# Modulation-sum reduction moved from the Vector to the Scalar engine, x loaded by column quarters, and wider PSUM rotation for attention outputs

A Trainium2 kernel in raw Bass, reviewed for correctness before it was run.

## The reference

~~~python
import jax, jax.numpy as jnp
from jax import lax
import numpy as np
D_MODEL = 2048
BATCH = 1
SEQ = 256
DEPTH = 2
N_MIXERS = 2
N_HEADS = 16
HEAD_DIM = D_MODEL // N_HEADS
D_FF = 4 * D_MODEL
CONV_WIDTH = 3
Q_BLOCK = 128
N_ATTN_LAYERS = (DEPTH + 1) // 2
N_CONV_LAYERS = DEPTH // 2
N_MOD = 6
DEEPNORM_ALPHA = (2.0 * DEPTH) ** 0.25
DEEPNORM_BETA = (8.0 * DEPTH) ** -0.25
LN_EPS = 1e-5
MOD_INIT_SCALE = 0.1
kernel_name = "hybrid_stickbreak_shortconv_deepnorm_adaln"
def layer_norm(x, g, b):
    xf = x.astype(jnp.float32)
    mu = jnp.mean(xf, axis=-1, keepdims=True)
    xc = xf - mu
    var = jnp.mean(xc * xc, axis=-1, keepdims=True)
    y = xc * lax.rsqrt(var + LN_EPS)
    return (y * g.astype(jnp.float32) + b.astype(jnp.float32)).astype(x.dtype)
def stick_breaking_attention(h, w_qkv, w_o):
    bsz, seq, _ = h.shape
    qkv = h @ w_qkv
    q, k, v = jnp.split(qkv, 3, axis=-1)
    q = q.reshape(bsz, seq, N_HEADS, HEAD_DIM)
    k = k.reshape(bsz, seq, N_HEADS, HEAD_DIM)
    v = v.reshape(bsz, seq, N_HEADS, HEAD_DIM)
    scale = HEAD_DIM ** -0.5
    outs = []
    for blk in range(seq // Q_BLOCK):
        start = blk * Q_BLOCK
        end = start + Q_BLOCK
        qb = q[:, start:end].astype(jnp.float32)
        kb = k[:, :end].astype(jnp.float32)
        vb = v[:, :end].astype(jnp.float32)
        z = jnp.einsum('bqhd,bkhd->bhqk', qb, kb) * scale
        t_idx = start + jnp.arange(Q_BLOCK)[:, None]
        s_idx = jnp.arange(end)[None, :]
        causal = s_idx < t_idx
        log_beta = jax.nn.log_sigmoid(z)
        log_1m = jnp.where(causal, jax.nn.log_sigmoid(-z), 0.0)
        log_stick = lax.cumsum(log_1m, axis=3, reverse=True) - log_1m
        a = jnp.where(causal, jnp.exp(log_beta + log_stick), 0.0)
        outs.append(jnp.einsum('bhqk,bkhd->bqhd', a, vb))
    o = jnp.concatenate(outs, axis=1).reshape(bsz, seq, D_MODEL).astype(h.dtype)
    return o @ w_o
def short_conv_mixer(h, w_in, conv_w, conv_b, w_out):
    bcu = h @ w_in
    b_gate, c_gate, u = jnp.split(bcu, 3, axis=-1)
    gated = c_gate * u
    y = lax.conv_general_dilated(
        gated, conv_w[:, None, :].astype(gated.dtype),
        window_strides=(1,), padding=[(CONV_WIDTH - 1, 0)],
        dimension_numbers=('NWC', 'WIO', 'NWC'),
        feature_group_count=D_MODEL) + conv_b
    return (b_gate * y) @ w_out
def sq_relu_mlp(h, w1, b1, w2, b2):
    return jnp.square(jax.nn.relu(h @ w1 + b1)) @ w2 + b2
def setup_inputs(seed: int = 0) -> dict:
    key = jax.random.key(seed)
    ks = jax.random.split(key, 20)
    d, f = D_MODEL, D_FF
    nrm = jax.random.normal
    x = nrm(ks[0], (BATCH, SEQ, d), jnp.float32)
    c = nrm(ks[1], (BATCH, d), jnp.float32)
    mod_w = nrm(ks[2], (DEPTH, d, N_MOD * d), jnp.float32) * (d ** -0.5) * MOD_INIT_SCALE
    mod_b = nrm(ks[3], (DEPTH, N_MOD * d), jnp.float32) * 0.01
    ln_g = 1.0 + 0.02 * nrm(ks[4], (DEPTH, 2, d), jnp.float32)
    ln_b = 0.02 * nrm(ks[5], (DEPTH, 2, d), jnp.float32)
    v_col_scale = jnp.concatenate([jnp.ones((2 * d,), jnp.float32),
                                   jnp.full((d,), DEEPNORM_BETA, jnp.float32)])
    attn_w_qkv = nrm(ks[6], (N_ATTN_LAYERS, d, 3 * d), jnp.float32) * (d ** -0.5) * v_col_scale
    attn_w_o = nrm(ks[7], (N_ATTN_LAYERS, d, d), jnp.float32) * (d ** -0.5) * DEEPNORM_BETA
    conv_w_in = nrm(ks[8], (N_CONV_LAYERS, d, 3 * d), jnp.float32) * (d ** -0.5)
    conv_w = nrm(ks[9], (N_CONV_LAYERS, CONV_WIDTH, d), jnp.float32) * (CONV_WIDTH ** -0.5)
    conv_b = nrm(ks[10], (N_CONV_LAYERS, d), jnp.float32) * 0.01
    conv_w_out = nrm(ks[11], (N_CONV_LAYERS, d, d), jnp.float32) * (d ** -0.5) * DEEPNORM_BETA
    mlp_w1 = nrm(ks[12], (DEPTH, d, f), jnp.float32) * (d ** -0.5) * DEEPNORM_BETA
    mlp_b1 = nrm(ks[13], (DEPTH, f), jnp.float32) * 0.01
    mlp_w2 = nrm(ks[14], (DEPTH, f, d), jnp.float32) * (f ** -0.5) * DEEPNORM_BETA
    mlp_b2 = nrm(ks[15], (DEPTH, d), jnp.float32) * 0.01
    return {"x": x, "c": c, "mod_w": mod_w, "mod_b": mod_b, "ln_g": ln_g, "ln_b": ln_b,
            "attn_w_qkv": attn_w_qkv, "attn_w_o": attn_w_o,
            "conv_w_in": conv_w_in, "conv_w": conv_w, "conv_b": conv_b, "conv_w_out": conv_w_out,
            "mlp_w1": mlp_w1, "mlp_b1": mlp_b1, "mlp_w2": mlp_w2, "mlp_b2": mlp_b2}
def reference(x, c, mod_w, mod_b, ln_g, ln_b, attn_w_qkv, attn_w_o,
              conv_w_in, conv_w, conv_b, conv_w_out, mlp_w1, mlp_b1, mlp_w2, mlp_b2):
    cond = jax.nn.silu(c)
    for i in range(DEPTH):
        mod = (cond @ mod_w[i] + mod_b[i])[:, None, :]
        sh_m, sc_m, g_m, sh_f, sc_f, g_f = jnp.split(mod, N_MOD, axis=-1)
        h = x * (1.0 + sc_m) + sh_m
        if i % N_MIXERS == 0:
            j = i // N_MIXERS
            y = stick_breaking_attention(h, attn_w_qkv[j], attn_w_o[j])
        else:
            j = i // N_MIXERS
            y = short_conv_mixer(h, conv_w_in[j], conv_w[j], conv_b[j], conv_w_out[j])
        x = layer_norm(DEEPNORM_ALPHA * x + (1.0 + g_m) * y, ln_g[i, 0], ln_b[i, 0])
        h = x * (1.0 + sc_f) + sh_f
        y = sq_relu_mlp(h, mlp_w1[i], mlp_b1[i], mlp_w2[i], mlp_b2[i])
        x = layer_norm(DEEPNORM_ALPHA * x + (1.0 + g_f) * y, ln_g[i, 1], ln_b[i, 1])
    return x
_drawn_inputs = setup_inputs
def setup_inputs(seed=0):
    import zlib
    import numpy as np
    out = dict(_drawn_inputs(seed))
    spreads = {}
    factors = {'mod_b': 5.646, 'conv_b': 8.0, 'mlp_b1': 8.0, 'mlp_b2': 5.372}
    for name, (base, spread) in spreads.items():
        noise = np.random.default_rng([zlib.crc32(name.encode()), seed]).standard_normal(out[name].shape)
        drawn = base * np.exp(spread * noise) if base else spread * noise
        out[name] = __import__('jax').numpy.asarray(drawn.astype(out[name].dtype))
    for name, factor in factors.items():
        out[name] = (out[name] * factor).astype(out[name].dtype)
    return out
~~~

## The kernel before

This version passed the check below.

Parts that the change does not touch are left out, as marked.

~~~python
from contextlib import ExitStack
import numpy as np
import concourse.bass as bass
from concourse import mybir
F32 = mybir.dt.float32
F32R = mybir.dt.float32r
ALU = mybir.AluOpType
ACT = mybir.ActivationFunctionType
P = 128
CREDIT_RAW = 8
CREDIT_SPLIT = 4
CREDIT_BANKS = 2
CREDIT_STAGE = 2
SHIFT_M, SCALE_M, GATE_M, SHIFT_F, SCALE_F, GATE_F = range(6)
UNITS = 6
def build_trunk(nc, x, c, mod_w, mod_b, ln_g, ln_b, attn_w_qkv, attn_w_o,
                conv_w_in, conv_w, conv_b, conv_w_out, mlp_w1, mlp_b1, mlp_w2, mlp_b2, out):
    _, T, D = x.shape
    DEPTH = mod_w.shape[0]
    FF = mlp_w1.shape[2]
    KT = D // P
    TT = T // P
    HEADS = KT
    GC = 512
    GT = GC // P
    NCH = 8
    CK = KT // NCH
    NG = D // GC
    FC = FF // D
    SLOTS = 4
    SPARES = 2
    HELD = SLOTS + SPARES
    ALPHA = (2.0 * DEPTH) ** 0.25
    EPS = 1e-5
    ZSCALE = float(P) ** -0.5
    LNS = 2 * DEPTH
    assert DEPTH == 2 and T == 2 * P and KT == 16 and conv_w.shape[1] == 3
    W_O = 3 * NG
    W_MLP = [W_O + NG, 0]
    W_CIN = W_MLP[0] + 2 * NG * FC
    W_COUT = W_CIN + 3 * NG
    W_MLP[1] = W_COUT + NG
    W_END = W_MLP[1] + 2 * NG * FC
    W_TAIL = [W_O, W_CIN - NG, W_COUT, W_END - NG]
    N_CHUNKS = W_END * NCH
    S_CONV = NG * FC
    S_MLP = [0, S_CONV + 2 * NG]
    U_MLP = [0, NG * FC + 3 * NG]
    U_CIN = NG * FC
    UNIT_GROUPS = ([W_MLP[0] + f * 2 * NG + g for f in range(FC) for g in range(NG)]
                   + [W_CIN + i for i in range(3 * NG)]
                   + [W_MLP[1] + f * 2 * NG + g for f in range(FC) for g in range(NG)])
    QUADS = P // 32
    SWAP_DMAS = 16 * QUADS
    QUARTERS = KT // GT
    PART_CH = GT // CK
    QK, QKV = 2 * NG, 3 * NG
    LEADING = 6
    VISITS = ([(0, g, (0,)) for g in range(LEADING)] + [(0, g, (1,)) for g in range(LEADING)]
              + [(0, g, (0, 1)) for g in range(LEADING, QKV)]
              + [(r, g, (0, 1)) for r in range(1, QUARTERS) for g in range(QKV)])
    CHUNKS = [(v, jj) for v, (_, _, jjs) in enumerate(VISITS) for jj in jjs]
    LAST_CHUNK = {v: n for n, (v, _) in enumerate(CHUNKS)}
    N_VISITS = len(VISITS)
    QC = QKV * PART_CH
# ... lines 66 to 68 left out
    MODT = UNITS * KT
    RING = 5
    WIDE = 2 * GC
    WT = WIDE // P
    HALVES = D // WIDE
    UNIT_ORDER = [GATE_M, SHIFT_F, SCALE_F, GATE_F, UNITS + SHIFT_M, UNITS + SCALE_M, UNITS + SHIFT_F,
                  UNITS + SCALE_F, UNITS + GATE_M, UNITS + GATE_F]
    GATES = [GATE_M, GATE_F, UNITS + GATE_M, UNITS + GATE_F]
    STARTS = QUARTERS + 1
    N_BLOCKS = STARTS + HALVES * len(UNIT_ORDER)
    PAIRS = KT // 2
    START_TILES = 2 * PAIRS
    PART_OPS = 2 * PAIRS + 1
    def start_tiles(b):
        return slice(b * GT // 2, (b + 1) * GT // 2) if b < 2 else slice((b - 1) * GT, b * GT)
    def unit_of(b):
        return UNIT_ORDER[(b - STARTS) // HALVES], (b - STARTS) % HALVES
    def block_of(unit, half=HALVES - 1):
        return STARTS + HALVES * UNIT_ORDER.index(unit) + half
    TURNED = STARTS + HALVES * UNIT_ORDER.index(GATE_F)
    def is_gate(b):
        return b >= STARTS and unit_of(b)[0] in GATES
    def previous_gate(b):
        return max(i for i in range(b) if is_gate(i))
    def gates_split(b):
        return sum(is_gate(i) for i in range(b + 1))
    def reduced(b):
        return sum(not is_gate(i) for i in range(2, b + 1))
    def gates_turned(b):
        return sum(is_gate(i) for i in range(TURNED, b + 1))
    def mods_written(b):
        return 2 * STARTS + sum(not is_gate(i) for i in range(STARTS, b + 1))
    def chained(i):
        if i < START_TILES:
            return i // PAIRS * PART_OPS + 2 * (i % PAIRS + 1)
        return 2 * PART_OPS + i - START_TILES + 1
    def tile_loaded(i):
        return 16 * sum(2 if s < START_TILES else 1 for s in range(i % RING, i + 1, RING))
    def block_chained(b):
        return PART_OPS * (b + 1) if b < 2 else chained(KT * b - 1)
    AHEAD = 4
    N_O, N_HEADS, N_MLP0 = W_O * NCH, W_O * NCH + SLOTS, W_MLP[0] * NCH
    FIRST_STEP = LEADING
    TILES_FIRST = START_TILES
    X_LOAD, X_TURN = 9, 14
    HEAD_TILES = {s: 1 for s in range(3, 16) if s != 13} | {16: 2, 17: 2, 18: 1}
    N_HEAD_TILES = sum(HEAD_TILES.values())
    SCORES_AT = {N_O - 10: 0, N_O - 7: 1, N_O - 2: 2}
    SOFT_AT = {N_O - 5: 0, N_O - 1: 1, N_O + SLOTS - 1: 2}
    SOFTPLUS_AT = {N_O - 3: 0, N_O - 1: 1, N_O + 2: 2}
    HEADS_BLOCK, HEADS_SUM, HEADS_WRITE = 8, 12, 13
    SUMS_AFTER = {18: 2, 38: 3, 52: 4, 69: 5, 82: 6, 92: 7, N_HEADS + 6: 9, N_HEADS + 21: 10}
    WRITE_AFTER = {20: 2, 42: 3, 56: 4, 73: 5, 86: 6, 96: 7, N_HEADS + 10: 9, N_HEADS + 27: 10}
    TWO_TILES = (10, 13, 16, 18, 30, 36, 42, 48, 54, 60, 66, 71, 76, 81, 86, 90, 94)
    NO_TILES = (19, 20, 21, 22, 23)
    def start_tile(n):
        return PAIRS + (n - 1) * PAIRS // (LEADING - 1)
    LOADED_AHEAD = (8, 9, 11, 12, 13, 13)
    def tiles_early(n):
        if n < N_O:
            return 0 if n <= FIRST_STEP or n in NO_TILES else 2 if n in TWO_TILES else 1
        return int(n < N_HEADS + 22)
    TURN_BEHIND = {5: (0,), 6: (1,), 7: (2, 3)}
    H_HIGH_ORDER = [(0, 0), (0, 1), (0, 2), (1, 0), (1, 1), (0, 3), (1, 2), (1, 3)]
    H_LOW_ORDER = [(0, 0), (0, 1), (1, 0), (0, 2), (1, 1), (0, 3), (1, 2), (1, 3)]
# ... lines 134 to 156 left out
    TILES_OF = [tiles_early(n) for n in range(N_MLP0)]
    TURN_AT, PART_AT, FOLD_AT, MOD_AT, LINE_AT, ROW_AT = {}, {}, {}, {}, {}, {}
# ... lines 159 to 179 left out
    GATE_AT = {n: b for n, b in SUMS_AFTER.items() if is_gate(b)}
    TILE_AT = [TILES_FIRST]
# ... lines 182 to 184 left out
    V_C, V_MODB, V_LNG = 0, KT, KT + DEPTH * MODT
    V_LNB = V_LNG + LNS * KT
    V_CW = V_LNB + LNS * KT
    V_CB = V_CW + 3 * KT
    V_B1 = V_CB + KT
    V_ALL = V_B1 + DEPTH * FF // P
    ctx = ExitStack()
    with ctx:
        def sb(name, shape, dt=F32):
            return ctx.enter_context(nc.sbuf_tensor(name, shape, dt))
        def sem(name):
            return ctx.enter_context(nc.semaphore(name))
        with ExitStack() as early:
            q_t = early.enter_context(nc.sbuf_tensor("q_t", [P, KT, T], F32))
            k_t = early.enter_context(nc.sbuf_tensor("k_t", [P, KT, T], F32))
            v_tok = early.enter_context(nc.sbuf_tensor("v_tok", [P, TT, D], F32))
            early.enter_context(nc.sbuf_tensor("under_res", [P, TT, D], F32))
        with ExitStack() as early:
            early.enter_context(nc.sbuf_tensor("under_hid", [P, 2, KT, T], F32R))
            spare_high = early.enter_context(nc.sbuf_tensor("spare_high", [P, SPARES, CK, GC], F32R))
            spare_low = early.enter_context(nc.sbuf_tensor("spare_low", [P, SPARES, CK, GC], F32R))
# ... lines 206 to 218 left out
        with ExitStack() as before_tails:
            masked = before_tails.enter_context(nc.sbuf_tensor("masked", [P, P], F32R))
        gated = sb("gated", [P, GT, T + 2])
        ZC = T + P
# ... lines 223 to 225 left out
        with ExitStack() as before_mlp:
            gate_high = before_mlp.enter_context(nc.sbuf_tensor("gate_high", [P, WIDE], F32R))
        turned_parts = sb("turned_parts", [P, WIDE])
        with ExitStack() as before_heads:
            gate_low = before_heads.enter_context(nc.sbuf_tensor("gate_low", [P, WIDE], F32R))
# ... lines 231 to 242 left out
        sums = sb("sums", [P, WT])
        part_sums = sb("part_sums", [P, QUADS * WT])
        folded = sb("folded", [P, QUADS, WT])
        gate_cols = sb("gate_cols", [P, WT])
        gate_bias = sb("gate_bias", [P, len(GATES) - 1, HALVES, WT])
        moments = sb("moments", [P, TT, 2])
        roots = sb("roots", [P, TT, 4])
        eps = roots[:, 0, 3:4]
        ROOT_STEPS = 4
        SC1, A_, B_ = range(3)
        CENTRED = (1, 2, 0)
        mean_diag, neg_ident = stage[:, 0, 0, 0:P], stage[:, 0, 0, P:2 * P]
        bank = [ctx.enter_context(nc.psum_tensor(f"bank{i}", [P, 512], F32)) for i in range(8)]
        mod_ps = bank[4]
        z_ps = [bank[(5, 6, 7, 0)[s % 4]] for s in range(HEADS - 1)] + [bank[4]]
        o_ps = [bank[2][:, 0:T], bank[3][:, 0:T]]
        x_ps = [bank[5], bank[6], bank[7], bank[4]]
        gate_ps = [bank[4], bank[7]]
        def turned_sums(b):
            return bank[4], bank[1 if b == HEADS_BLOCK else 7]
        c_ps = bank[5][:, 0:KT]
        def start_ps(v):
            return bank[2 * (v % 2)], bank[2 * (v % 2) + 1]
        def x_in_ps(k):
            return bank[5 + k % GT // 2][:, T * (k % 2):T * (k % 2 + 1)]
        def h0_pieces(b):
            if b == 0:
                return [(slice(k, k + 1), stage[:, 0, k:k + 1]) for k in range(GT // 2)]
            return [(start_tiles(b), stage[:, 0, GT // 2:GT] if b == 1 else stage[:, (b - 1) % 2])]
        H0_PIECES = [sum(len(h0_pieces(i)) for i in range(b + 1)) for b in range(STARTS)]
        LEAD = 3
        STEPS = HEADS + 3
        MASK = 2.0 ** 100
# ... lines 276 to 294 left out
        lifted = sem("lifted")
        pads = sem("pads")
        hidden_high = sem("hidden_high")
        squared = sem("squared")
        mod_chain = sem("mod_chain")
        gate_upper = sem("gate_upper")
        gate_split = sem("gate_split")
        mod_sums = sem("mod_sums")
        mod_reduced = sem("mod_reduced")
        mod_done = sem("mod_done")
        gate_done = sem("gate_done")
        biases_in = sem("biases_in")
        mod_turned = sem("mod_turned")
        parts_summed = sem("parts_summed")
        fold_in = sem("fold_in")
        fold_used = sem("fold_used")
        gate_formed = sem("gate_formed")
        line_out = sem("line_out")
        gate_rows = sem("gate_rows")
# ... lines 314 to 358 left out
        END = W_END - NG + NG - 1
        LAST = [w + NG - 1 for w in W_TAIL[:LNS - 1]]
        FIRST = [w + NG for w in W_TAIL[:LNS - 1]]
# ... lines 362 to 389 left out
        gate_lines = nc.dram_tensor("gate_lines", (HALVES * (len(GATES) - 1), WIDE), F32, kind="Internal").ap()
# ... lines 391 to 396 left out
        def turned_h(q):
            return sig_rows[:, q * GC:(q + 1) * GC].rearrange("p (m t) -> p m t", m=GT)
        def cols(g):
            return slice(g * GC, (g + 1) * GC)
        def toks(t):
# ... lines 402 to 404 left out
        def _(sp_):
# ... lines 406 to 419 left out
            def load_chunk(n):
# ... lines 421 to 425 left out
                else:
                    rows, k0, col = weights(n // NCH)
                    k = k0 + CK * (n % NCH)
                    src = rows[:, k:k + CK, col:col + GC]
                sp_.wait_ge(raw_used, n + 1)
                sp_.dma_start(raw[:, n % NCH, :, :], src).then_inc(raw_in[n % NCH], 16)
            def load_tiles(i0, i1):
                for i in range(i0, i1):
                    b, k = divmod(i, KT)
                    if i >= RING:
                        sp_.wait_ge(mod_chain, chained(i - RING))
                    if b == 0:
                        part, pair = divmod(i, PAIRS)
# ... lines 439 to 442 left out
                    elif b < QUARTERS:
                        sp_.dma_start(mod_raw[:, i % RING, :].rearrange("p (a n) -> p a n", a=2),
                                      mod_units[:, k, 0:2, b * GC:(b + 1) * GC]).then_inc(mod_in[i % RING], 16)
                    else:
                        unit, half = unit_of(b + 1)
                        col = unit % UNITS * D + half * WIDE
                        sp_.dma_start(mod_raw[:, i % RING, :], mod_rows[unit // UNITS][:, k, col:col + WIDE]
                                      ).then_inc(mod_in[i % RING], 16)
            x_rows = x[0].rearrange("(t p) d -> p t d", p=P)
            load_tiles(0, PAIRS)
            sp_.dma_start(res[:, :, 0:GC], x_rows[:, :, 0:GC]).then_inc(x_in, 16)
            load_chunk(0)
            for n in range(1, LEADING):
                load_tiles(LOADED_AHEAD[n - 1], LOADED_AHEAD[n])
                load_chunk(n)
            load_tiles(LOADED_AHEAD[LEADING - 1], START_TILES)
            for n in range(FIRST_STEP, N_HEADS + AHEAD):
                load_chunk(n)
                if n == X_LOAD:
                    sp_.dma_start(res[:, :, GC:D], x_rows[:, :, GC:D]).then_inc(x_in, 16)
                m = n - 1 if n < QC - 1 else n - AHEAD
                if FIRST_STEP <= m and (n < QC - 1 or n >= QC - 2 + AHEAD):
                    load_tiles(TILE_AT[m], TILE_AT[m] + TILES_OF[m])
            heads0 = TILE_AT[N_HEADS] - N_HEAD_TILES
            for i in range(AHEAD):
                load_chunk(N_HEADS + AHEAD + i)
                load_tiles(heads0 + i * N_HEAD_TILES // AHEAD, heads0 + (i + 1) * N_HEAD_TILES // AHEAD)
            load_tiles(TILE_AT[N_HEADS], TILE_AT[N_HEADS + AHEAD])
            def swap_quads(u):
                i = u - U_CIN
                if 0 < i <= NG:
                    sp_.wait_ge(y_copied, i)
                else:
                    sp_.wait_ge(post_done, CREDIT_STAGE + (u if i <= 0 else u - NG))
                sp_.wait_ge(banks_free, UNIT_GROUPS[u] + BANK0 + CREDIT_BANKS + 1)
                for a in range(QUADS):
                    sp_.dma_start(feat_quads[:, a, :], turned_quads[32 * a:32 * (a + 1)]).then_inc(swapped, 16)
            def fold_sums(b):
                i = b - TURNED
                sp_.wait_ge(parts_summed, i + 1)
                if i:
                    sp_.wait_ge(fold_used, i)
                for a in range(QUADS):
                    sp_.dma_start(folded[:, a, :], part_sums[32 * a:32 * (a + 1)]).then_inc(fold_in, 16)
            def write_line(b):
                i = gates_turned(b) - 1
                sp_.wait_ge(gate_formed, i + 1)
                sp_.dma_start(gate_lines[i].rearrange("(q m) -> q m", m=WT), gate_cols[:, :]).then_inc(line_out, 16)
            def load_row(b):
                i = gates_turned(b) - 1
                sp_.wait_ge(line_out, 16 * (i + 1))
                sp_.wait_ge(banks_free, BANK0 + CREDIT_BANKS + W_TAIL[i // HALVES] + NG)
                sp_.dma_start(gate_row[:, i % HALVES * WIDE:(i % HALVES + 1) * WIDE],
                              gate_lines[i].partition_broadcast(P)).then_inc(gate_rows, 16)
# ... lines 497 to 514 left out
            for t in range(TT):
                for i, q in enumerate(range(NG) if t < TT - 1 else (NG - 1,) + CENTRED):
                    sp_.wait_ge(out_done, NG * t + i + 1)
                    sp_.dma_start(o_rows[:, t, cols(q)], res[:, t, cols(q)]).then_inc(out_dma, 16)
            sp_.wait_ge(out_dma, 16 * NG * TT)
        @block.gpsimd
        def _(pool):
# ... lines 522 to 553 left out
            for n in range(LNS - 1):
                pool.wait_ge(mod_done, mods_written(block_of(need[n])))
                coefficients(n)
                if n == 1:
                    pool.wait_ge(xn_done, TT * NG * 2)
                    pool.memset(gated[:, :, 0:2], 0.0).then_inc(pads, 1)
        COEF_DONE = [4 * (n + 1) for n in range(LNS - 1)]
        @block.scalar
        def _(act):
# ... lines 563 to 571 left out
            for b, parts in enumerate(batches):
                row = 0 if b else KT
                for part in parts:
                    n = part.shape[0]
                    act.dma_start(vrow[row:row + n, b, :], part).then_inc(small_in, 16)
                    row += n
            act.nop().then_inc(banks_free, CREDIT_BANKS)
# ... lines 579 to 581 left out
            act.wait_ge(turned, 5)
            act.activation(vec[:, 0:V_CW], bank[7][:, 0:V_CW], ACT.Copy).then_inc(turned_out, 1)
            act.activation(vec[:, V_CW:V_ALL], bank[6][:, 0:V_ALL - V_CW], ACT.Copy).then_inc(turned_out, 1)
            def load_gate_biases():
                for i, unit in enumerate(GATES):
# ... lines 587 to 601 left out
            def high(n):
                if n in GATE_AT:
                    b = GATE_AT[n]
                    act.wait_ge(mod_chain, block_chained(b))
                    if gates_split(b) > 1:
                        act.wait_ge(mod_sums, previous_gate(b) + 1)
                    act.activation(gate_high[:, :], mod_acc[:, b % 2, :], ACT.Copy).then_inc(gate_upper, 1)
                act.wait_ge(raw_in[n % NCH], n // NCH * 16 + 16)
                act.wait_ge(chunk_mult, free_after(n) + 1 + CREDIT_SPLIT)
                act.activation(chunk_slots(n)[0], raw[:, n % NCH], ACT.Copy).then_inc(high_done, 1)
            def highs(w, late=None, first=SLOTS, late_at=SLOTS + 2):
                for j in range(first, NCH):
                    high(w * NCH + j)
                    if late and j == late_at:
                        late()
                for j in range(SLOTS):
                    high((w + 1) * NCH + j)
                act.wait_ge(chunk_mult, w * NCH + (CREDIT_SPLIT + NCH))
            def soft_log(s):
                e = soft[s % 2]
# ... lines 622 to 643 left out
            def put_back(v):
                act.wait_ge(parts_out, sum(goes_on(u) for u in range(2, v + 1)))
                for dst, src in visit_banks(v):
                    ins = act.activation(dst, src, ACT.Copy)
                ins.then_inc(banks_free, 1)
            def make_h0(b):
                act.wait_ge(cond_dve, b + 4)
                act.wait_ge(turned, 5 + max(b, 1))
                for ks, rows in h0_pieces(b):
# ... lines 653 to 655 left out
                    act.wait_ge(h_act, ks.stop)
                    act.activation(h_high[:, ks, :], rows, ACT.Copy).then_inc(h0_high, 1)
            def attend(a):
                act.wait_ge(att_cum, a + 1)
# ... lines 660 to 678 left out
                        put_back(v + 2)
                if n != LEADING + 1:
                    high(n)
                if n % QC == QC - 1 and n // QC + 1 < QUARTERS:
                    make_h0(n // QC + 2)
                if n == QC:
                    load_gate_biases()
            def output_high(o):
                act.wait_ge(att_o, o + 1)
                act.activation(h_high[:, o, :], o_ps[o % 2], ACT.Copy).then_inc(att_hi, 1)
            for s in range(LEAD, HEADS + 2):
                if s < HEADS:
                    soft_log(s)
                attend(s - 2)
                if s >= 4:
                    output_high(s - 4)
            for o in range(HEADS - 2, HEADS):
                output_high(o)
            def make_h(n, t, q):
                i = (n * TT + t) * NG + q
                act.wait_ge(xn_turned, i + 1)
                if t:
                    act.wait_ge(h_done, h_lows(n, 0, q))
                elif n:
                    act.wait_ge(h_done, h_lows(n - 1, 1, q))
                for m in range(GT):
# ... lines 705 to 708 left out
            def make_h_high(n, t, q):
                act.wait_ge(x_free, (n * TT + t) * NG + q + 1)
                act.activation(h_high[:, q * GT:(q + 1) * GT, toks(t)], turned_h(q), ACT.Copy).then_inc(h_high_done, 1)
            def make_both(n, t, q):
                make_h(n, t, q)
                make_h_high(n, t, q)
            def root(n, t):
# ... lines 716 to 720 left out
                act.activation(r, r, ACT.Exp, scale=-0.5).then_inc(root_act, 1)
            def tail(n, before=None):
                w0 = W_TAIL[n]
                for g in range(NG - 1):
# ... lines 725 to 730 left out
                if n == LNS - 1:
                    root(n, 0)
                    act.activation(neg_ident, ident[:], ACT.Copy, scale=-1.0).then_inc(neg_done, 1)
                    act.wait_ge(neg_done, 1)
                    act.wait_ge(ln_chain, ROOT_STEPS * (n * TT + 1) + 1)
# ... lines 736 to 767 left out
            def turned_hidden(layer, f, g):
# ... lines 769 to 777 left out
                if f == 0 and g == NG // 2:
                    act.wait_ge(res_done, 2 * TT * HALVES * (2 * layer + 1))
                act.activation(by_quads(hid_high[:, g * GT:(g + 1) * GT, :]), feat, ACT.Copy).then_inc(hidden_high, 1)
            def mlp(layer):
                for f in range(FC):
# ... lines 783 to 793 left out
            def turned_conv(i):
                act.wait_ge(swapped, SWAP_DMAS * (U_CIN + i + 1))
                act.activation(by_quads(y[:, i * GT:(i + 1) * GT, :]), feat, ACT.Copy).then_inc(y_copied, 1)
            for i in range(3 * NG):
                highs(W_CIN + i, (lambda: turned_conv(i - 1)) if 0 < i <= NG else None, SLOTS if i else NCH)
# ... lines 799 to 801 left out
        def _(dve):
# ... lines 803 to 811 left out
            def add_tiles(i0, i1):
                for i in range(i0, i1):
# ... lines 814 to 816 left out
                    if b == 0:
# ... lines 818 to 829 left out
                        if pair == PAIRS - 1:
                            dve.wait_ge(mod_chain, chained(i))
                            dve.tensor_tensor(sums[0], sums[0], sums[1], ALU.add).then_inc(mod_chain, 1)
                        continue
                    acc = mod_acc[:, (b + 1) % 2, :]
                    if k == 0:
                        dve.tensor_scalar(acc, rows, cond[:, 1, k:k + 1], None, ALU.mult).then_inc(mod_chain, 1)
                    else:
                        dve.wait_ge(mod_chain, chained(i - 1))
                        dve.scalar_tensor_tensor(out=acc, in0=rows, scalar=cond[:, 1, k:k + 1], in1=acc,
                                                 op0=ALU.mult, op1=ALU.add).then_inc(mod_chain, 1)
            def write_block(b):
                dve.wait_ge(mod_sums, b + 1)
                if not is_gate(b) and b > 1:
                    for i, ps in enumerate(turned_sums(b)):
                        dve.tensor_reduce(sums[:, i * GT:(i + 1) * GT], ps[:, :].rearrange("p (m n) -> p m n", m=GT),
                                          mybir.AxisListType.X, ALU.add).then_inc(mod_reduced, 1)
                    dve.wait_ge(mod_reduced, 2 * reduced(b))
                if b < STARTS:
                    ks = start_tiles(b)
                    n = ks.stop - ks.start
                    dve.wait_ge(turned_out, 2)
                    for part, unit in ((0, SHIFT_M), (1, SCALE_M)):
                        t = unit * KT + ks.start
                        dve.tensor_tensor(mod[:, t:t + n], (sums if b > 1 else mod_ps)[:, n * part:n * (part + 1)],
                                          vec[:, V_MODB + t:V_MODB + t + n], ALU.add).then_inc(mod_done, 1)
                    dve.wait_ge(mod_done, 2 * (b + 1))
                    dve.tensor_scalar(coef0[:, ks], mod[:, t:t + n], 1.0, 1.0, ALU.add, ALU.mult
                                      ).then_inc(cond_dve, 1)
                    return
                unit, half = unit_of(b)
                if is_gate(b):
                    dve.wait_ge(gate_in, 16 * (GATES.index(unit) + 1))
                    for i in range(2):
# ... lines 864 to 867 left out
                dve.tensor_tensor(mod[:, t:t + WT], sums[:, 0:WT], vec[:, V_MODB + t:V_MODB + t + WT],
                                  ALU.add).then_inc(mod_done, 1)
            def turn_sums(b):
                cols_ = mod_acc[:, b % 2, :]
# ... lines 872 to 878 left out
            def sum_parts(b):
                dve.wait_ge(mod_turned, b - TURNED + 1)
                dve.tensor_reduce(part_sums[:, :], turned_parts[:, :].rearrange("p (n j) -> p n j", j=32),
                                  mybir.AxisListType.X, ALU.add).then_inc(parts_summed, 1)
            def finish_sums(b):
# ... lines 884 to 897 left out
                dve.tensor_tensor(mod[:, t:t + WT], sums[:, 0:WT], vec[:, V_MODB + t:V_MODB + t + WT],
                                  ALU.add).then_inc(mod_done, 1)
            def gate_ready(n):
                if n:
# ... lines 902 to 962 left out
            for n in range(LEADING + 2, N_O + SLOTS):
                step(n)
                if n in SOFTPLUS_AT:
                    softplus(SOFTPLUS_AT[n])
            head_tile = TILE_AT[N_HEADS] - N_HEAD_TILES
            for s in range(LEAD, STEPS + 1):
                if s < HEADS:
                    softplus(s)
                o = s - 4
                if o >= 0:
                    dve.wait_ge(att_hi, o + 1)
                    dve.tensor_tensor(h_low[:, o, :], o_ps[o % 2], h_high[:, o, :].bitcast(F32),
                                      ALU.subtract).then_inc(att_lo, 1)
                if s == HEADS_WRITE:
                    write_block(HEADS_BLOCK)
                add_tiles(head_tile, head_tile + HEAD_TILES.get(s, 0))
                head_tile += HEAD_TILES.get(s, 0)
            def take(n, g, t):
                w = W_TAIL[n] + g
                if g == NG - 1 and t == 0:
                    dve.wait_ge(half_mult, n + 1)
                else:
                    dve.wait_ge(chunk_mult, w * NCH + CREDIT_SPLIT + NCH)
                gate_ready(n)
                ins = dve.scalar_tensor_tensor(out=scaled[:, t, :], in0=gate_row[:, cols(g)], scalar=1.0,
                                               in1=bank[2 * (g % 2) + t][:, :], op0=ALU.add, op1=ALU.mult)
                if t == 0:
                    ins.then_inc(ln_tmp, 1)
# ... lines 991 to 1003 left out
            def weigh(q):
                rows = res[:, TT - 1, cols(q)]
                dve.wait_ge(ln_stat, (LNS - 1) * NG * TT + TT * (NG - 1))
                dve.tensor_tensor(rows, rows, g_last[:, cols(q)], ALU.mult).then_inc(out_weighted, 1)
            def take_both(n, g):
                for t in range(TT):
# ... lines 1010 to 1036 left out
            def residual(n, i):
# ... lines 1038 to 1046 left out
                ins.then_inc(res_done, 1)
            def tail(n, before=None):
                w0 = W_TAIL[n]
                for g in range(NG - 1):
# ... lines 1051 to 1199 left out
            def finish(t, q, rows):
                dve.scalar_tensor_tensor(out=res[:, t, cols(q)], in0=rows, scalar=roots[:, t, 1:2],
                                         in1=b_last[:, cols(q)], op0=ALU.mult, op1=ALU.add).then_inc(out_done, 1)
            variance(n, 0)
            for q in range(NG):
# ... lines 1205 to 1217 left out
            for i, q in enumerate(CENTRED):
                dve.wait_ge(out_mult, i + 1)
                finish(TT - 1, q, bank[4 + q][:, :])
        @block.tensor
        def _(pe):
            pe.nop().then_inc(chunk_mult, CREDIT_SPLIT)
            pe.wait_ge(consts, 5)
            pe.wait_ge(c_in, 16)
            pe.transpose(c_ps, vrow[0:KT, 0, :], ident[0:KT, 0:KT]).then_inc(c_turned, 1)
            pe.wait_ge(small_in, 16 * 7)
            rows = [KT + MODT, MODT, 2 * LNS * KT, 4 * KT, DEPTH * FF // P]
            at = [0, KT + MODT, V_LNG, 0, V_B1 - V_CW]
            for b, n in enumerate(rows):
                dst = bank[7 if b < 3 else 6]
                pe.transpose(dst[:, at[b]:at[b] + n], vrow[0:n, b, :], ident[0:n, 0:n]).then_inc(turned, 1)
            def turn_x(q):
                pe.wait_ge(x_in, 32 if q else 16)
                if q:
                    pe.wait_ge(h0_high, H0_PIECES[q])
                else:
                    pe.wait_ge(cond_dve, 3)
                    pe.wait_ge(turned_out, 2)
                for k in range(GT * q, GT * (q + 1)):
                    for t in range(TT):
                        ins = pe.transpose(x_in_ps(k)[:, toks(t)], res[:, t, k * P:(k + 1) * P], ident[:])
                ins.then_inc(turned, 1)
            turn_x(0)
            def feature_row(dsts, k, wh, wl, first, last):
                for m in range(GT):
                    c = slice(m * P, (m + 1) * P)
                    dst = dsts[m // 2][:, T * (m % 2):T * (m % 2 + 1)]
                    pe.matmul(dst, wh[:, c], h_high[:, k, :], start=first and m % 2 == 0, stop=False,
                              skip_group_check=True)
# ... lines 1251 to 1266 left out
            def sum_mod(b):
# ... lines 1268 to 1276 left out
                elif b > 1:
                    for t in range(WT):
                        dst = turned_sums(b)[t // GT][:, t % GT * P:(t % GT + 1) * P]
                        ins = pe.transpose(dst, acc[:, t * P:(t + 1) * P], ident[:])
                else:
                    for t in range(WT // 2):
                        ins = pe.matmul(mod_ps[:, t:t + 1], acc[:, t * P:(t + 1) * P], ones[:, 0:1].bitcast(F32),
                                        start=True, stop=True)
                ins.then_inc(mod_sums, 1)
            def sum_after(n):
                if n in SUMS_AFTER:
                    sum_mod(SUMS_AFTER[n])
            pe.wait_ge(consts, 9)
            def scores(s):
                z = z_ps[s]
                if s == HEADS - 1:
                    pe.wait_ge(mod_reduced, 2 * reduced(HEADS_BLOCK))
                elif s >= 4:
                    pe.wait_ge(att_a, s - 3)
                pe.matmul(z[:, 0:T], k_t[:, s, 0:P], q_t[:, s, :], start=True, stop=False,
                          skip_group_check=True)
                pe.matmul(z[:, T:ZC], k_t[:, s, P:T], q_t[:, s, P:T], start=False, stop=False,
                          skip_group_check=True)
                pe.matmul(z[:, 0:ZC].rearrange("p (b q) -> p b q", b=3)[:, 0:3:2, :], masked[:],
                          neg_tri[:].unsqueeze(1).broadcast_to([P, 2, P]), start=False, stop=True,
                          skip_group_check=True).then_inc(att_z, 1)
            def sums(a):
                z, m = z_ps[a], sp[a % 3]
                pe.wait_ge(att_sp, a + 1)
                pe.matmul(z[:, 0:T], neg_tri[:].bitcast(F32), m[:, 0:T], start=False, stop=False, skip_group_check=True)
                pe.matmul(z[:, P:T], neg_ones[:], m[:, T:ZC], start=False, stop=False, skip_group_check=True)
                pe.matmul(z[:, T:ZC], neg_tri[:].bitcast(F32), m[:, T:ZC], start=False, stop=True,
                          skip_group_check=True).then_inc(att_cum, 1)
            def output(o):
                dst = o_ps[o % 2]
                if o == 0:
                    pe.wait_ge(banks_free, BANK0 + CREDIT_BANKS + W_O)
                pe.wait_ge(att_a, o + 1)
                if o >= 2:
                    pe.wait_ge(att_lo, o - 1)
                pe.matmul(dst, v_tok[:, 0, o * P:(o + 1) * P], probs[:, o % 3, 0:T],
                          start=True, stop=False, skip_group_check=True)
                pe.matmul(dst[:, P:T], v_tok[:, 1, o * P:(o + 1) * P], probs[:, o % 3, T:ZC],
                          start=False, stop=True, skip_group_check=True).then_inc(att_o, 1)
            sum_mod(0)
            for n, (v, jj) in enumerate(CHUNKS):
                r, g, jjs = VISITS[v]
                if jj == jjs[0]:
                    pe.wait_ge(banks_free, v + 1)
                pe.wait_ge(raw_used, CREDIT_RAW + n + 1)
                wh, wl = w_high[:, n % SLOTS], w_low[:, n % SLOTS]
                for kk in range(CK):
# ... lines 1329 to 1333 left out
                    else:
                        for t in range(TT):
                            ins = token_row(v % 2, t, r * GT + k, wh[:, kk, :], wl[:, kk, :], h_high, h_low,
                                            begins, ends)
                ins.then_inc(chunk_mult, 1)
                if n == LEADING - 2:
                    sum_mod(1)
                sum_after(n)
                if n % QC == X_TURN and n // QC + 1 < QUARTERS:
                    turn_x(n // QC + 1)
                if n in SCORES_AT:
                    if SCORES_AT[n] == LEAD - 1:
                        sums(0)
                        pe.wait_ge(mod_reduced, 2 * reduced(HEADS_BLOCK - 1))
                    scores(SCORES_AT[n])
            pe.wait_ge(banks_free, BANK0 + CREDIT_BANKS + W_O - 1)
            def chunk(w, par, j, tiles, high, low):
                pe.wait_ge(raw_used, w * NCH + CREDIT_RAW + j + 1)
                wh, wl = chunk_slots(w * NCH + j)
                for kk in range(CK):
                    for t in tiles:
                        k = CK * j + kk
                        ins = token_row(par, t, k, wh[:, kk, :], wl[:, kk, :], high, low, k == 0, k == KT - 1)
# ... lines 1357 to 1408 left out
            def first_group(n):
# ... lines 1410 to 1419 left out
                for j in range(SLOTS, NCH):
                    pe.wait_ge(h_done, h_lows(n, 1, j * CK // GT))
                    chunk(w, 0, j, range(TT), h_high, h_low).then_inc(chunk_mult, 1)
                    sum_after(w * NCH + j)
            def heads(s):
# ... lines 1425 to 1433 left out
            def o_ready(j):
                pe.wait_ge(att_lo, CK * (j + 1))
            def o_ready_first(j):
                if j in (1, 2):
# ... lines 1438 to 1479 left out
_INS = ["x", "c", "mod_w", "mod_b", "ln_g", "ln_b", "attn_w_qkv", "attn_w_o", "conv_w_in", "conv_w",
        "conv_b", "conv_w_out", "mlp_w1", "mlp_b1", "mlp_w2", "mlp_b2"]
def kernel(**inputs):
# ... lines 1483 to 1486 left out
    for name in _INS:
        a = np.ascontiguousarray(inputs[name])
        arrays[f"in_{name}"] = a
        args.append(nc.dram_tensor(f"in_{name}", a.shape, mybir.dt.from_np(a.dtype), kind="ExternalInput").ap())
    shape = inputs["x"].shape
    out = nc.dram_tensor("out", shape, F32, kind="ExternalOutput").ap()
# ... lines 1493 to 1496 left out
~~~

## The change

The change takes load off the Vector engine by letting the Scalar engine sum the transposed modulation partials of the early non-gate blocks, with in-place copies in PSUM that write an accumulator column each. It loads the rest of x a quarter at a time, shortly before each quarter is transposed, so that weights and modulation tiles get the DMA queues first. Head outputs rotate over three PSUM banks for the first six heads and the last head gets a bank of its own, so the Tensor engine waits less for evacuation. The modulation block inside the head loop is summed and written one step earlier.

~~~diff
--- before.py
+++ after.py
@@ -91,10 +91,12 @@
     def previous_gate(b):
         return max(i for i in range(b) if is_gate(i))
     def gates_split(b):
         return sum(is_gate(i) for i in range(b + 1))
-    def reduced(b):
-        return sum(not is_gate(i) for i in range(2, b + 1))
+    def by_act(b):
+        return 2 <= b < TURNED and b != HEADS_BLOCK and not is_gate(b)
+    def summed(b):
+        return sum(by_act(i) for i in range(2, b + 1))
     def gates_turned(b):
         return sum(is_gate(i) for i in range(TURNED, b + 1))
     def mods_written(b):
         return 2 * STARTS + sum(not is_gate(i) for i in range(STARTS, b + 1))
@@ -109,17 +111,17 @@
     AHEAD = 4
     N_O, N_HEADS, N_MLP0 = W_O * NCH, W_O * NCH + SLOTS, W_MLP[0] * NCH
     FIRST_STEP = LEADING
     TILES_FIRST = START_TILES
-    X_LOAD, X_TURN = 9, 14
-    HEAD_TILES = {s: 1 for s in range(3, 16) if s != 13} | {16: 2, 17: 2, 18: 1}
+    X_LOAD, X_TURN = {9: 1, 29: 2, 53: 3}, 14
+    HEADS_BLOCK, HEADS_SUM, HEADS_WRITE = 8, 11, 12
+    HEAD_TILES = {s: 1 for s in range(3, 16) if s != HEADS_WRITE} | {16: 2, 17: 2, 18: 1}
     N_HEAD_TILES = sum(HEAD_TILES.values())
     SCORES_AT = {N_O - 10: 0, N_O - 7: 1, N_O - 2: 2}
     SOFT_AT = {N_O - 5: 0, N_O - 1: 1, N_O + SLOTS - 1: 2}
     SOFTPLUS_AT = {N_O - 3: 0, N_O - 1: 1, N_O + 2: 2}
-    HEADS_BLOCK, HEADS_SUM, HEADS_WRITE = 8, 12, 13
     SUMS_AFTER = {18: 2, 38: 3, 52: 4, 69: 5, 82: 6, 92: 7, N_HEADS + 6: 9, N_HEADS + 21: 10}
-    WRITE_AFTER = {20: 2, 42: 3, 56: 4, 73: 5, 86: 6, 96: 7, N_HEADS + 10: 9, N_HEADS + 27: 10}
+    WRITE_AFTER = {22: 2, 42: 3, 56: 4, 73: 5, 86: 6, 96: 7, N_HEADS + 10: 9, N_HEADS + 27: 10}
     TWO_TILES = (10, 13, 16, 18, 30, 36, 42, 48, 54, 60, 66, 71, 76, 81, 86, 90, 94)
     NO_TILES = (19, 20, 21, 22, 23)
     def start_tile(n):
         return PAIRS + (n - 1) * PAIRS // (LEADING - 1)
@@ -254,9 +256,10 @@
         mean_diag, neg_ident = stage[:, 0, 0, 0:P], stage[:, 0, 0, P:2 * P]
         bank = [ctx.enter_context(nc.psum_tensor(f"bank{i}", [P, 512], F32)) for i in range(8)]
         mod_ps = bank[4]
         z_ps = [bank[(5, 6, 7, 0)[s % 4]] for s in range(HEADS - 1)] + [bank[4]]
-        o_ps = [bank[2][:, 0:T], bank[3][:, 0:T]]
+        O_BANK = [2, 3, 1] * 2 + [2, 3] * 4 + [2, 5]
+        o_ps = [bank[i][:, 0:T] for i in O_BANK]
         x_ps = [bank[5], bank[6], bank[7], bank[4]]
         gate_ps = [bank[4], bank[7]]
         def turned_sums(b):
             return bank[4], bank[1 if b == HEADS_BLOCK else 7]
@@ -300,8 +303,9 @@
         gate_upper = sem("gate_upper")
         gate_split = sem("gate_split")
         mod_sums = sem("mod_sums")
         mod_reduced = sem("mod_reduced")
+        mod_summed = sem("mod_summed")
         mod_done = sem("mod_done")
         gate_done = sem("gate_done")
         biases_in = sem("biases_in")
         mod_turned = sem("mod_turned")
@@ -457,10 +461,11 @@
                 load_chunk(n)
             load_tiles(LOADED_AHEAD[LEADING - 1], START_TILES)
             for n in range(FIRST_STEP, N_HEADS + AHEAD):
                 load_chunk(n)
-                if n == X_LOAD:
-                    sp_.dma_start(res[:, :, GC:D], x_rows[:, :, GC:D]).then_inc(x_in, 16)
+                if n in X_LOAD:
+                    part = cols(X_LOAD[n])
+                    sp_.dma_start(res[:, :, part], x_rows[:, :, part]).then_inc(x_in, 16)
                 m = n - 1 if n < QC - 1 else n - AHEAD
                 if FIRST_STEP <= m and (n < QC - 1 or n >= QC - 2 + AHEAD):
                     load_tiles(TILE_AT[m], TILE_AT[m] + TILES_OF[m])
             heads0 = TILE_AT[N_HEADS] - N_HEAD_TILES
@@ -608,8 +613,18 @@
                     act.activation(gate_high[:, :], mod_acc[:, b % 2, :], ACT.Copy).then_inc(gate_upper, 1)
                 act.wait_ge(raw_in[n % NCH], n // NCH * 16 + 16)
                 act.wait_ge(chunk_mult, free_after(n) + 1 + CREDIT_SPLIT)
                 act.activation(chunk_slots(n)[0], raw[:, n % NCH], ACT.Copy).then_inc(high_done, 1)
+                if n in WRITE_AFTER and by_act(WRITE_AFTER[n]):
+                    sum_turned(WRITE_AFTER[n])
+            def sum_turned(b):
+                act.wait_ge(mod_sums, b + 1)
+                if summed(b) > 1:
+                    act.wait_ge(mod_done, mods_written(b - 1) if b > STARTS else 2 * b)
+                for t in range(WT):
+                    ps = turned_sums(b)[t // GT][:, t % GT * P:(t % GT + 1) * P]
+                    ins = act.activation(ps, ps, ACT.Copy, accum_out=sums[:, t:t + 1])
+                ins.then_inc(mod_summed, 1)
             def highs(w, late=None, first=SLOTS, late_at=SLOTS + 2):
                 for j in range(first, NCH):
                     high(w * NCH + j)
                     if late and j == late_at:
@@ -684,9 +699,9 @@
                 if n == QC:
                     load_gate_biases()
             def output_high(o):
                 act.wait_ge(att_o, o + 1)
-                act.activation(h_high[:, o, :], o_ps[o % 2], ACT.Copy).then_inc(att_hi, 1)
+                act.activation(h_high[:, o, :], o_ps[o], ACT.Copy).then_inc(att_hi, 1)
             for s in range(LEAD, HEADS + 2):
                 if s < HEADS:
                     soft_log(s)
                 attend(s - 2)
@@ -839,13 +854,15 @@
                         dve.scalar_tensor_tensor(out=acc, in0=rows, scalar=cond[:, 1, k:k + 1], in1=acc,
                                                  op0=ALU.mult, op1=ALU.add).then_inc(mod_chain, 1)
             def write_block(b):
                 dve.wait_ge(mod_sums, b + 1)
-                if not is_gate(b) and b > 1:
+                if by_act(b):
+                    dve.wait_ge(mod_summed, summed(b))
+                elif b == HEADS_BLOCK:
                     for i, ps in enumerate(turned_sums(b)):
                         dve.tensor_reduce(sums[:, i * GT:(i + 1) * GT], ps[:, :].rearrange("p (m n) -> p m n", m=GT),
                                           mybir.AxisListType.X, ALU.add).then_inc(mod_reduced, 1)
-                    dve.wait_ge(mod_reduced, 2 * reduced(b))
+                    dve.wait_ge(mod_reduced, 2)
                 if b < STARTS:
                     ks = start_tiles(b)
                     n = ks.stop - ks.start
                     dve.wait_ge(turned_out, 2)
@@ -970,9 +987,9 @@
                     softplus(s)
                 o = s - 4
                 if o >= 0:
                     dve.wait_ge(att_hi, o + 1)
-                    dve.tensor_tensor(h_low[:, o, :], o_ps[o % 2], h_high[:, o, :].bitcast(F32),
+                    dve.tensor_tensor(h_low[:, o, :], o_ps[o], h_high[:, o, :].bitcast(F32),
                                       ALU.subtract).then_inc(att_lo, 1)
                 if s == HEADS_WRITE:
                     write_block(HEADS_BLOCK)
                 add_tiles(head_tile, head_tile + HEAD_TILES.get(s, 0))
@@ -1230,9 +1247,9 @@
             for b, n in enumerate(rows):
                 dst = bank[7 if b < 3 else 6]
                 pe.transpose(dst[:, at[b]:at[b] + n], vrow[0:n, b, :], ident[0:n, 0:n]).then_inc(turned, 1)
             def turn_x(q):
-                pe.wait_ge(x_in, 32 if q else 16)
+                pe.wait_ge(x_in, 16 * (q + 1))
                 if q:
                     pe.wait_ge(h0_high, H0_PIECES[q])
                 else:
                     pe.wait_ge(cond_dve, 3)
@@ -1289,9 +1306,9 @@
             pe.wait_ge(consts, 9)
             def scores(s):
                 z = z_ps[s]
                 if s == HEADS - 1:
-                    pe.wait_ge(mod_reduced, 2 * reduced(HEADS_BLOCK))
+                    pe.wait_ge(mod_reduced, 2)
                 elif s >= 4:
                     pe.wait_ge(att_a, s - 3)
                 pe.matmul(z[:, 0:T], k_t[:, s, 0:P], q_t[:, s, :], start=True, stop=False,
                           skip_group_check=True)
@@ -1307,14 +1324,15 @@
                 pe.matmul(z[:, P:T], neg_ones[:], m[:, T:ZC], start=False, stop=False, skip_group_check=True)
                 pe.matmul(z[:, T:ZC], neg_tri[:].bitcast(F32), m[:, T:ZC], start=False, stop=True,
                           skip_group_check=True).then_inc(att_cum, 1)
             def output(o):
-                dst = o_ps[o % 2]
+                dst = o_ps[o]
                 if o == 0:
                     pe.wait_ge(banks_free, BANK0 + CREDIT_BANKS + W_O)
                 pe.wait_ge(att_a, o + 1)
-                if o >= 2:
-                    pe.wait_ge(att_lo, o - 1)
+                before = [i for i in range(o) if O_BANK[i] == O_BANK[o]]
+                if before:
+                    pe.wait_ge(att_lo, before[-1] + 1)
                 pe.matmul(dst, v_tok[:, 0, o * P:(o + 1) * P], probs[:, o % 3, 0:T],
                           start=True, stop=False, skip_group_check=True)
                 pe.matmul(dst[:, P:T], v_tok[:, 1, o * P:(o + 1) * P], probs[:, o % 3, T:ZC],
                           start=False, stop=True, skip_group_check=True).then_inc(att_o, 1)
@@ -1343,9 +1361,9 @@
                     turn_x(n // QC + 1)
                 if n in SCORES_AT:
                     if SCORES_AT[n] == LEAD - 1:
                         sums(0)
-                        pe.wait_ge(mod_reduced, 2 * reduced(HEADS_BLOCK - 1))
+                        pe.wait_ge(mod_summed, summed(HEADS_BLOCK - 1))
                     scores(SCORES_AT[n])
             pe.wait_ge(banks_free, BANK0 + CREDIT_BANKS + W_O - 1)
             def chunk(w, par, j, tiles, high, low):
                 pe.wait_ge(raw_used, w * NCH + CREDIT_RAW + j + 1)
~~~

## The check

The check is the build for the chip, then a run in the instruction-level simulator with its race detector on. The run must end, and the outputs must be finite and agree with the reference within bounds. The ways it can end:

A. it passes
B. a data race: two accesses to the same memory (SBUF, PSUM or DRAM) that nothing orders, a PSUM bank conflict among them
C. a semaphore race: a wait that different increments can meet, or an increment or clear that is not ordered with a wait and can change what the wait sees
D. deadlock or hang: instructions wait on each other for ever, whether the build finds the cycle, the simulator stops, or the run times out
E. NaN or inf turns up in an output or on the way
F. wrong values: finite, but they differ from the reference by more than the check allows
G. a read of memory that was never written or still holds another tile's data, or an access out of bounds
H. the build refuses the kernel: no space, an operand or instruction that the hardware rules do not allow, or a check of the builder such as low-precision accumulation
I. the chip stops the program with an error

## The review, before the run

**Which blocks move.** `TURNED` is 11 and blocks 5 and 6 are gates. `by_act` therefore holds for 2, 3, 4, 7, 9 and 10, and `summed` gives 1, 2, 3, 4, 5, 6. `WRITE_AFTER` names each once, at n = 22, 42, 56, 96, 110 and 127. Block 8 stays on DVE, so `mod_reduced` ends at 2, which matches both remaining waits.

**`sums` buffer.** ACT writes it and DVE reads it after `dve.wait_ge(mod_summed, summed(b))`. Reuse is guarded by `mod_done`:
- Blocks 3 and 4 wait for 6 and 8.
- Block 7 waits for `mods_written(6)` = 10, block 9 for 12, block 10 for 13.

Each value covers the last DVE read of the previous contents. Block 8's DVE reductions follow block 7's wait. The columns match the old layout: `t` picks bank `t // GT` and a 128-column piece, and the eight transposes fill both banks. Only the last activation signals; `put_back` already relies on in-order completion on ACT.

**Banks 4 and 7.** PE's next transposes need the next block's tile chain. DVE adds most of those tiles after `write_block`, which now waits for ACT, so the order is kept. `scores(2)` on bank 7 waits for `mod_summed` of 4. The later x transposes depend on DVE work after the write at 127.

**Deadlock at n = 94.** PE waits for ACT's sum of block 7, issued after `high(96)`. That copy should need only chunk 92. `soft_log(2)`, which needs the blocked scores, is at step 99. `attend(0)` needs `sums(0)`, issued before the wait. In the old version DVE wrote block 7 at step 96, so ACT probably already reached this copy while PE stood at the same point.

The other sums come at least four chunks after their `sum_mod`, and moving block 2 from 20 to 22 restores that distance. `make_h0(2)` comes at 23, so its coefficient can arrive in time.

**`mod_acc` reuse.** Block 2's tiles end at step 18 and none are added in 19–23. Block 4, which reuses its half, starts at step 38, long after the write at 22.

**Attention output banks.** `O_BANK` has 16 entries. Waiting on `before[-1] + 1` covers the last evacuation of the same bank:
- Head 8 waits for 7, head 14 for 13.
- Bank 1 is free before the heads by the existing `banks_free` wait. Head 5 waits for head 2.
- Head 15 on bank 5 follows `z_ps[12]`; `att_a` of 16 covers that read.

The tight spot is bank 1 between head 5 and `sum_mod(8)` at step 11. Block 8 has nine tiles before the head loop and takes seven more at s = 3 to 9. Its last tile comes after DVE's subtraction for head 5 in program order. The tile-chain dependency therefore orders PE's write after both reads. `scores(15)` then waits for both reductions before the output projection uses bank 1.

**Head tiles.** Skipping s = 12 instead of 13 leaves 17 tiles. The sum at PE step 11 needs DVE step 9, and the write at step 12 needs PE step 11. There is no cycle.

**x loads.** Several DMAs share `x_in`, and a later DMA's partial increments could meet an earlier wait; the Trainium skill's page "DMA: Bandwidth & Descriptors" describes this. Quarter 2 is issued after chunk 29's `raw_used`, which implies that chunk 21 was split and chunk 17 multiplied, after PE's wait for 32 at n = 14. Quarter 3 at 53 implies chunk 41, after the wait at 38. The first pair keeps the previous timing. Later readers of `res` follow PE's wait for 64.

**Numerics and rules.** Copy and accumulation are fp32, PSUM output is fp32, and each `sums` column is overwritten. The order of 128 additions may differ, which is negligible.

**Least trust.** The omitted bodies of `sum_mod`, `heads` and the ACT loop deserve least trust: a leftover use of `reduced`, or an ACT step before `high(96)` that needs chunk 95, would break the kernel. The accumulator form with `ACT.Copy` in place comes next.

Chances: A 0.80, B 0.06, C 0.03, D 0.05, E 0.01, F 0.02, G 0.01, H 0.02, I 0.00.

Forecast: A

## The result

The version passed the check. It also gave the right result on a Trainium2 chip.

## Which parts matter

Each of these was run through the same check:

- the change without its part at lines 461 to 688 (from `if n == X_LOAD:`) of the kernel before: deadlocked ("DeadlockException: Deadlock detected! / simulate(): machine quiescent with 15 timeline(s) still parked — deadlock: /   core 0 I-10731: parked on SemWait { wait: SyncWait { sync_type: semaphore, id: 103, ant_name: Some("x_in"), wait_mode: sem_ge_imm, wait_value: Some(32), wait_reg: None }, receive_overhead_ns: 12 }")

## Why

The full version is case A: it passed the check and gave the right result on a Trainium2 chip. One run with a part left out supports one link directly. The other links below rest on counting.

**x by quarters.** PE now waits `pe.wait_ge(x_in, 16 * (q + 1))`, and SP issues one DMA at each n in `X_LOAD`. `QC` is 24 and `X_TURN` is 14, so quarters 1, 2 and 3 are turned after chunks 14, 38 and 62. Their loads are issued after the loads of chunks 9, 29 and 53.

The run without the part at lines 461 to 688 shows this pairing. There `X_LOAD` is already a dict, while SP still tests `if n == X_LOAD:`, which is never true. In code order:
- SP issues only the first x DMA, before its loop, so `x_in` stops at 16.
- PE reaches `turn_x(1)` after chunk 14 and waits for 32. This is the only wait for that value in the code shown, and it fits the message.

Nobody holds the missing increment, because no instruction produces it. That variant also lacks `sum_turned`, so `mod_summed` has no producer either. PE stops before `sum_mod(2)` at 18, so the run says nothing about that link.

All x loads share `x_in`. With two in flight, increments of the later one could meet an earlier wait. The load at 29 needs 30 counts of `raw_used`, 8 of them credit, so chunk 21 is already used. With four slots that implies chunk 17 was multiplied, past PE's wait at 14. By the same count, an issue before n = 27 would lose this order (not run).

**`sums`.** DVE reads after `dve.wait_ge(mod_summed, summed(b))`. ACT overwrites only after `act.wait_ge(mod_done, mods_written(b - 1) if b > STARTS else 2 * b)`. The values are 6, 8, 10, 12 and 13 for blocks 3, 4, 7, 9 and 10, which cover every earlier read, block 8's on DVE included. With a wait one block lower the tile chain would still carry that order: `sum_mod(b)` needs tiles that DVE adds after the previous block's write (not run).

**Banks 4 and 7.** Block 2's tiles end at step 18, and steps 19 to 23 add none. Block 3's tiles therefore follow `write_block(2)` at 22, which waits for ACT. PE's next transposes need those tiles. At 94, `scores(2)` on bank 7 waits for `mod_summed` of 4. ACT raises it after `high(96)`, while PE has finished chunk 94. The pass shows there is no cycle. The chunk that `high(96)` needs is set in lines left out.

**Output banks.** `O_BANK` puts heads 2 and 5 in bank 1. `before[-1] + 1` makes head 5 wait for head 2. `sum_mod(8)` also writes bank 1, at head step 11. Counting tiles, 121 come before the head loop, so block 8 (tiles 112 to 127) has nine and needs seven more, at s = 3 to 9. DVE subtracts head 5 at s = 9 before adding that last tile, so the tile chain orders PE's write behind the read.

`[2, 3, 1] * 3` would put head 8 in bank 1. It is subtracted at s = 12, after block 8's last tile at s = 9, so the tile chain would no longer keep block 8's transposes off it, and nothing else shown does (not run). Leaving ACT at `o_ps[o % 2]` would make it read head 2 from head 0's bank (not run).

**Not settled.** The body of `heads` and part of `sum_mod` are left out. No run isolates the accumulator copies, the bank rotation or the earlier head step.

## On a chip

The skill's PSUM page says that colliding reads near the edge of the overlap window can be wrong even without an error being raised. Here the version also gave the right result on a Trainium2 chip. Nothing shown says how often it ran there or with what engine timing.

## The review in hindsight

The forecast was right. A step that carried weight was counting block 8's tiles: "nine tiles before the head loop and takes seven more at s = 3 to 9". That turned a shared bank 1 into an order carried by the tile chain. The work on `x_in` was also sound, and the run with a part left out confirms that PE's wait for 32 depends on SP's second x load.

One step was softer than the rest. For the wait at chunk 94 the review says ACT "probably already reached this copy". It argues from the old version's schedule, because the definition of `free_after` is left out. It marked that place as least trusted.

## What to carry to other kernels

When a single load is split into several on one semaphore, count each wait against a DMA that is actually issued. In the run with a part left out, a test on the loop index that no longer matched the new table left PE waiting for 32 for ever. Also check that a later load cannot be in flight together with an earlier one while a wait for the earlier one alone is open, because its partial increments can meet that wait. When a constant changes type from a number to a table, look at every comparison that uses it.
